# A change to a kernel

A Trainium2 kernel in raw Bass. Each change is traced through the code before it is run; then its result is given, and at the end why.

## The inputs

From the reference program:

~~~python
D_MODEL = 1024
BATCH = 1
SEQ = 256
DEPTH = 2
HEAD_DIM = 64
A_WIDTH = D_MODEL // 2
A_HEADS = A_WIDTH // HEAD_DIM
DILATED_BRANCHES = ((128, 1), (512, 4), (2048, 16))
BLOCK = 128
B_WIDTH = D_MODEL // 2
B_GROUPS = 4
B_GROUP_CH = B_WIDTH // B_GROUPS
CHUNK = 128
C_WIDTH = D_MODEL // 2
CONV_WIDTH = 31
D_WIDTH = D_MODEL // 2
D_HEADS = D_WIDTH // HEAD_DIM
N_BUCKETS = 32
MAX_DISTANCE = 2048
N_GROUPS = 4
EXPERTS_PER_GROUP = 4
N_EXPERTS = N_GROUPS * EXPERTS_PER_GROUP
EXPERT_TOP_K = 2
D_EXPERT = D_MODEL // 2
EPS = 1e-6
NEG = -1e30
N_EVEN = (DEPTH + 1) // 2
N_ODD = DEPTH // 2
DEPTH_2 = 1
GRID_W = 64
D_A = D_MODEL
A_BLOCKS = 16
A_BW = D_A // A_BLOCKS
CONV_W = 4
RG_C = 8.0
N_HEADS = 16
D_B = N_HEADS * HEAD_DIM
WIN_R = 8
WIN_C = 16
IN_SPLITS = (D_A, D_A, D_B, D_B, D_B, D_B, D_MODEL, D_MODEL)
IN_COLS = sum(IN_SPLITS)
_drawn_inputs = setup_inputs
def setup_inputs(seed=0):
    out = dict(first_inputs(seed))
    for name, value in second_inputs(seed + 1).items():
        if name != "x":
            out[name + "_2"] = value
    return out
def setup_inputs(seed=0):
    import zlib
    import numpy as np
    out = dict(_drawn_inputs(seed))
    spreads = {}
    factors = {'ev_gmlp_ln_g': 3.842,
     'ev_gmlp_ln_b': 8.0,
     'ev_b_s': 2.827,
     'od_b_dw': 7.937,
     'od_conv_ln_g': 2.678,
     'od_conv_ln_b': 8.0,
     'moe_b_group': 8.0,
     'moe_b_router': 8.0,
     'g_pre_2': 3.391,
     'b_r_f_2': 50.764,
     'b_i_f_2': 29.635,
     'b_r_b_2': 59.419,
     'b_i_b_2': 29.833,
     'rpb_2': 8.0,
     'g_final_2': 8.53,
     'conv_b_2': 4.234}
    for name, (base, spread) in spreads.items():
        noise = np.random.default_rng([zlib.crc32(name.encode()), seed]).standard_normal(out[name].shape)
        drawn = base * np.exp(spread * noise) if base else spread * noise
        out[name] = __import__('jax').numpy.asarray(drawn.astype(out[name].dtype))
    for name, factor in factors.items():
        out[name] = (out[name] * factor).astype(out[name].dtype)
    return out
~~~

## The kernel

This version passes the check below. Parts that the changes do not touch are left out, as marked.

~~~python
from contextlib import ExitStack
import numpy as np
import concourse.bass as bass
from concourse import mybir
F32 = mybir.dt.float32
BF16 = mybir.dt.bfloat16
I32 = mybir.dt.int32
ALU = mybir.AluOpType
ACT = mybir.ActivationFunctionType
AX = mybir.AxisListType.X
P = 128
D = 1024
KT = D // P
S = 256
# ... lines 15 to 91 left out
def program(nc, a, out):
    ctx = ExitStack()
    with ctx:
        named = {}
        def sem(name):
            if name not in named:
                named[name] = ctx.enter_context(nc.semaphore(name))
            return named[name]
# ... lines 100 to 119 left out
        rgc = sb("rgc", [P, 48])
# ... lines 121 to 124 left out
        ps = [ctx.enter_context(nc.psum_tensor(f"bank{n}", [P, 512], F32)) for n in range(8)]
        def at(kb, *shape):
            n = int(np.prod(shape))
            v = arena[:, int(kb * 256):int(kb * 256) + n]
            if len(shape) == 2:
                v = v.rearrange("p (a b) -> p a b", b=shape[1])
            if len(shape) == 3:
                v = v.rearrange("p (a b c) -> p a b c", b=shape[1], c=shape[2])
            return v
        xn = at(0, TT, D)
        hT = at(8, KT, S)
# ... lines 136 to 149 left out
        crs = at(56.5, S)
        e_sb, sp_sb, att_sb = at(57.5, 4, 384), at(69.5, 4, 384), at(66.5, 2, 384)
        neg_ge, neg_ones = at(82, P), at(82.5, P)
        gate_diag, logit_parts = at(44, D), at(48, S)
        rt = at(24, 1024)
        sel = rt[:, 960:980]
        is_slot = at(28, TT, 2, P)
        pick, pick_g = at(30, TT, P), at(31, TT, P)
        x_cur, g_cur, silu_g = at(56, KT, P), at(60, S), at(61, HW)
        x_squares, z_squares = at(16, TT, D), at(24, TT, D)
        hid, hidT, y_pair = at(64, HW), at(66, 4, P), at(68, D)
        o_w = [at(24, 4096), at(40, 4096), at(56, 4096)]
        o_hidT, o_silu = at(16, 4, S), at(20, 4, S)
        fn_bc = at(72, D)
        zbT = at(0, KT, S)
        xa_raw = at(36, KT, 3 + S)
        gaT = at(36, KT, S)
        xc = at(44.5, KT, S)
        gbT = at(44.5, KT, S)
        yaT = at(52.5, KT, S)
        rg_t, rg_ti, rg_root = ([at(66.5 + 2 * n + w, S) for w in range(2)] for n in range(3))
# ... lines 171 to 177 stand in the diff
        ge = kc[:, K_GE:K_GE + P]
        lt = kc[:, K_LT:K_LT + P]
        ones = kc[:, K_ONE:K_ONE + P]
        low_diag = kc[:, K_NEG:K_NEG + P]
        bias_dram = nc.dram_tensor("bias_rows_dram", (8, 384), F32, kind="Internal").ap()
        rpb_dram = nc.dram_tensor("rpb_rows_dram", (16, 7, P), F32, kind="Internal").ap()
        rpb_pad, rpb_back = at(67, 7, P), at(70.5, 7, P)
        gates_dram = nc.dram_tensor("gate_rows_dram", (3, D), F32, kind="Internal").ap()
        affine_dram = nc.dram_tensor("affine_rows_dram", (LAYERS, 2, D), F32, kind="Internal").ap()
        def by_row(v):
            return v.rearrange("p (a k) -> p k a", k=KT)
        def bc(ap, shape):
            return ap.to_broadcast(shape)
        loaded = [sem(f"ring_loaded{n}") for n in range(RING)]
        bank_full = [sem(f"bank_full{n}") for n in range(4)]
        bank_free = [sem(f"bank_free{n}") for n in range(4)]
        unit_done = sem("unit_done")
        dense = {}
        for name in ("ev0 ev1 ev2 ev4 ev3 mixA evo0 evo1 gateB "
                     "od0 od1 od2 od3 od4 odo0 odo1 gateD "
                     "in0 in1 in4 in6 in8 in2 in3 in10 in11 in12 in13 in5 in7 in9 "
# ... lines 199 to 233 left out
        beside_near = {0: "in3", 1: "in10", 2: "in11", 3: "in12", 4: "in13", 5: "in5", 6: "in7", 7: "in9",
# ... lines 235 to 249 left out
            def wait(self):
                self.eng.wait_ge(self.sem, self.n)
# ... lines 252 to 269 left out
        rows = [(0, rows_of(a["b_ada"]), 96), (96, rows_of(a["b_c_2"]), 24), (120, rows_of(a["c"]), 8)]
        place = CV_C2
        for name, n in (("c_2", 8), ("norm1_g", 16), ("norm2_g", 16), ("g_pre_2", 8), ("od_b_dw", 4),
                        ("od_conv_ln_g", 4), ("od_conv_ln_b", 4), ("conv_b_2", 8), ("b_r_f_2", 8),
                        ("b_i_f_2", 8), ("b_r_b_2", 8), ("b_i_b_2", 8), ("lam_f_2", 8), ("lam_b_2", 8)):
            rows.append((place, rows_of(a[name]), n))
            place += n
        assert place == CV_DW
        n_first = len(rows)
        for j in range(4):
            rows.append((2 * P + CONV * j, a["od_w_dw"][0, :, j * P:(j + 1) * P], CONV))
        rows.append((3 * P, rows_of(a["conv_w_2"][0]), 32))
        ready_rows = {"urgent": rows[0:3], "norms": rows[3:n_first], "taps": rows[n_first:]}
# ... lines 283 to 333 left out
        def _(pe):
# ... lines 335 to 350 left out
            def by_channel(name, rhs, halves=(0, 1), arrived=lambda k: None):
                if 0 in halves:
                    held[name] = weights()
                w = held[name]
                for b in halves:
                    k0 = bank_of(name, b)
                    for t in range(2):
                        c = (2 * b + t) * P
                        for k in range(KT):
                            if b == 0 and t == 0:
                                arrived(k)
                            mm = pe.matmul(ps[k0][:, t * S:(t + 1) * S], w[:, k, c:c + P], rhs[:, k, :],
                                           start=(k == 0), stop=(k == KT - 1))
                    mm.then_inc(unit_done if b else bank_full[k0], 1)
# ... lines 365 to 470 left out
            def turn_rows(which, blocks):
                rows_wait(pe, which)
                for n, rows in blocks:
                    mm = pe.transpose(ps[5][:, n * P:n * P + rows], stage[0:rows, n, :], ident[0:rows, 0:rows])
# ... lines 475 to 493 left out
            def scores(h):
# ... lines 495 to 499 left out
                p0 = 64 * (h % 2)
                q, k = qT[p0:p0 + 64, h // 2 % 4, :], kT[p0:p0 + 64, h // 2 % 4, :]
# ... lines 502 to 522 left out
            def stick_values(p):
                pe.wait_ge(sem("probsT_ready"), 8 + 2 * p + 2)
                bank = stick_bank(2 * p)
                outs = [bank[64 * half:64 * half + 64, 0:S] for half in range(2)]
                vs = [v_tok[:, :, 64 * (2 * p + half):64 * (2 * p + half) + 64] for half in range(2)]
                for half in range(2):
                    pe.matmul(outs[half], vs[half][:, 0, :], att_sb[:, half, 0:S], start=True, stop=True)
                for half in range(2):
                    mm = pe.matmul(outs[half][:, P:S], vs[half][:, 1, :], att_sb[:, half, S:S + P], start=False, stop=True,
# ... lines 532 to 543 left out
            def turn_near(h):
                n = 16 + h
                pe.wait_ge(sem("probs_ready"), n + 1)
                if h % 2:
                    pe.wait_ge(sem("probsT_ready"), n)
# ... lines 549 to 554 left out
            def pair_values(p):
                pe.wait_ge(sem("probsT_ready"), 16 + 2 * p + 2)
# ... lines 557 to 569 left out
            def values(n, h):
                pe.wait_ge(sem("probsT_ready"), n + 1)
# ... lines 572 to 576 left out
            def experts(layer):
# ... lines 578 to 582 left out
                for r in range(2):
                    for g in range(4):
                        state_there(2 * layer + 1)(4 * r + g)
                        mm = pe.matmul(ps[4][32 * g:32 * g + 32, 0:S], rw[:, 4 * r + g, :], hT[:, 4 * r + g, :],
# ... lines 587 to 645 left out
                def chunks(bank, lhs, k, m0, cut, n, start, stop):
                    s0 = (first + m0) % RING
                    for g in range(CHUNKS):
                        col, e = CHUNK * g, int(g >= n)
                        mm = pe.matmul(bank[col:col + CHUNK, :], lhs[:, k, col:col + CHUNK], ring[:, (s0 + e) % RING, cut],
                                       start=start, stop=stop, tile_position=(0, col))
                    return mm
                def gate_up(j, n):
                    pe.wait_ge(sem("x_cur_act"), j + (done + 1))
                    for bank, m0 in ((4, 0), (5, 2)):
                        landed(m0, j)
                        landed(m0 + 1, j)
                        for k in range(KT):
                            if bank == 4 and k == 4:
                                pe.wait_ge(sem("x_cur_dve"), j + (done + 1))
                            mm = chunks(ps[bank], x_cur, k, m0, slice(k * 512, k * 512 + 512), n,
# ... lines 662 to 694 left out
                def down(j, n):
                    pe.wait_ge(sem("hidT_ready"), j + (done + 1))
                    for half in range(2):
                        for f in range(4):
                            mm = chunks(ps[6 + half], hidT, f, 4,
                                        slice(f * D + half * 512, f * D + half * 512 + 512), n,
# ... lines 701 to 746 left out
            def late_experts(layer):
                with pe.Fori(0, LATE) as j:
                    there = pe.value_load(late[0:1, layer, 0, bass.ds(j, 1)], min_val=0, max_val=1)
                    with pe.If(there > 0):
                        for m, w in enumerate(o_w[:2]):
                            pe.wait_ge(sem(f"o_loaded{layer}{m}"), j * 16 + 16)
                            wv = w.rearrange("p (k c) -> p k c", c=512)
                            for c in range(4):
                                for k in range(KT):
                                    mm = pe.matmul(ps[2 * m + c // 2][:, (c % 2) * S:(c % 2) * S + S],
                                                   wv[:, k, c * P:(c + 1) * P], hT[:, k, :],
# ... lines 758 to 770 left out
            by_channel("ev0", hT, arrived=state_there(0))
            pe.wait_ge(sem("cv_ready"), 2)
            turn_rows("taps", ((2, 124), (3, 32)))
            by_channel("ev1", hT)
# ... lines 775 to 791 left out
            def beside_turn(h):
                if h < 2:
                    quarter_by_token("ev4", hT, 2 * h)
# ... lines 795 to 797 left out
                elif h < 5:
                    quarter_by_channel("ev3", hT, 2 * h - 6)
# ... lines 800 to 805 left out
            def beside_values(h):
                if h < 2:
                    quarter_by_token("ev4", hT, 2 * h + 1)
                elif h == 2:
                    group_main(1, (3,))
                elif h < 5:
                    if h == 3:
                        group_columns(1)
                    quarter_by_channel("ev3", hT, 2 * h - 5)
# ... lines 815 to 818 left out
            by_token("ev2", hT, first_dilated)
# ... lines 820 to 841 left out
            by_channel("od0", hT, arrived=state_there(2))
            by_channel("od1", hT)
            group_main(4)
            by_channel("od2", hT)
            group_columns(4)
            by_channel("od3", hT)
            group_main(5)
            def first_scores():
# ... lines 850 to 855 left out
                for ct in range(4):
                    mm = pe.matmul(ps[4][:, S:2 * S], ones, cacc[:, ct, :], start=(ct == 0), stop=(ct == 3))
                mm.then_inc(sem("conv_sums_full"), 1)
            by_token("od4", hT, first_scores)
# ... lines 860 to 867 left out
            for ct in range(4):
                mm = pe.matmul(ps[2][:, S:2 * S], ones, csq[:, ct, :], start=(ct == 0), stop=(ct == 3))
# ... lines 870 to 875 left out
            for part in (range(4, 8), range(4)):
                for b in range(TT):
                    k0 = bank_of("odo0", b)
                    for k in part:
                        if b == 0 and k >= 4:
                            pe.wait_ge(sem("o_taken"), 8 + 2 * (k - 3))
                        elif b == 0 and k == 0:
                            pe.wait_ge(sem("conv_ready"), 2)
                        mm = pe.matmul(ps[k0][:, :], oT[:, k, b * P:(b + 1) * P], w[:, k, :], start=(k == 4), stop=(k == 3))
                    if part[0] == 0:
                        mm.then_inc(unit_done if b else bank_full[k0], 1)
            by_token("odo1", oT, arrived=first_tile(3))
            group_main(6, (0, 1))
            turn_tile(3, 1)
            experts(1)
            state_turned(1)
            by_channel("in0", hT, arrived=state_there(4))
            by_channel("in1", hT)
            by_channel("in4", hT)
            last_columns()
            by_channel("in6", hT)
# ... lines 897 to 936 stand in the diff
                turn_near(h0)
                if p == 6:
                    pe.wait_ge(sem("ya_ready"), KT)
                by_channel(name, yaT if name.startswith("pa") else hT, (0,))
                turn_near(h1)
                if p < 7:
                    pair_scores(p + 1)
                by_channel(name, yaT if name.startswith("pa") else hT, (1,))
                if p == 4:
                    taken(pe, "in9")
                pair_values(p)
            def heads_there(k):
                if k in (0, 6, 7):
                    pe.wait_ge(sem("yb_ready"), (1, 2, 3)[(0, 6, 7).index(k)])
            def merged_there(b, k):
                if b == 0 and k % 2 == 0:
                    pe.wait_ge(sem("merged_ready"), k // 2 + 1)
            by_channel("pb0", oT, arrived=heads_there)
            by_channel("pb1", oT)
            by_token("wo0", gaT, arrived=merged_there)
            by_token("wo1", gaT)
        @block.scalar
        def _(act):
            step = Steps(act, "act_steps")
# ... lines 961 to 984 left out
            def normalise():
                root(small[:, RSTD:RSTD + 2], "ms_ready", "root_ready")
                act.wait_ge(sem("rstd_ready"), 1)
                act.activation(xn[:, 1, :], x[:, 1, :], ACT.Copy, scale=small[:, RSTD + 1:RSTD + 2])\
                   .then_inc(sem("xn_ready_act"), 1)
            def turned():
                act.wait_ge(sem("gain_ready"), 1)
                for b in (0, 2):
                    act.wait_ge(sem("turned"), b + 1)
                    for k in (2 * b, 2 * b + 1):
                        act.activation(hT[:, k, :], ps[b][:, (k % 2) * S:(k % 2 + 1) * S], ACT.Identity,
                                       bias=mod[:, k:k + 1], scale=gs[:, 0, 0, k:k + 1]).then_inc(sem("hT_act"), 1)
            def square_half(t, h, squares):
                act.activation(half_of(squares, t, h), half_of(x, t, h), ACT.Square, scale=1.0 / 32, accum_out=sq(t, h))\
                   .then_inc(sem("x_sum"), 1)
            def tile_root(t, no, last_sum):
                act.wait_ge(sem("pre_ready"), 2 * no + t + 1)
                act.activation(of_tile(ROOT, t), last_sum, ACT.Sqrt, bias=of_tile(PRE, t)).then_inc(sem("tile_root"), 1)
            def tile_out(r, t):
# ... lines 1004 to 1010 left out
                for k in range(4):
                    ins = act.activation(hT[:, k, t * P:(t + 1) * P], turned_bank(r, t, 0)[:, k * P:(k + 1) * P],
                                         ACT.Identity, bias=mod[:, sh + k:sh + k + 1], scale=gs[:, r, 0, k:k + 1])
                    if t == 1:
                        ins.then_inc(sem("hT_act"), 1)
            def second_tile(r):
# ... lines 1017 to 1022 left out
                act.activation(dst, src, ACT.Copy, scale=of_tile(INV, 1)).then_inc(sem("xn_act"), 1)
            def state_norm(r):
                no = r - 1
                for t in range(TT):
                    for h in range(2):
                        act.wait_ge(sem("x_half"), 4 * no + 2 * t + h + 1)
                        square_half(t, h, x_squares)
                        if r == 4:
                            act.wait_ge(sem("z_half"), 2 * t + h + 1)
                            act.activation(half_of(z_squares, t, h), half_of(xn, t, h), ACT.Square, scale=1.0 / 32,
# ... lines 1033 to 1048 left out
            def take(name, b, dst, func=ACT.Copy, scale=1.0):
                src, free = full_at(act, name, b)
                v = src[:, :].rearrange("p (a b) -> p a b", b=dst.shape[2]) if len(dst.shape) == 3 else src[:, :]
                act.activation(dst, v, func, scale=scale).then_inc(free, 1)
            def both(name, dst, func=ACT.Copy, scale=1.0):
                take(name, 0, dst[:, 0:2, :], func, scale)
                take(name, 1, dst[:, 2:4, :], func, scale)
# ... lines 1056 to 1059 left out
            def softmax_exp(kind):
# ... lines 1061 to 1065 left out
                for m in range(2):
# ... lines 1067 to 1069 left out
                    ins = act.activation(p[:, m * S:m * S + width[m]], p[:, m * S:m * S + width[m]], ACT.Exp,
                                         bias=small[:, c:c + 1], **kw)
# ... lines 1072 to 1074 left out
            def softplus_log(h):
# ... lines 1076 to 1079 left out
                act.activation(e_sb[:, b, :], e_sb[:, b, :], ACT.Ln, bias=1.0).then_inc(sem("log_ready"), 1)
            def stick_exp(h):
                act.wait_ge(sem("probsT_full"), 8 + h + 1)
                act.activation(att_sb[:, h % 2, :], stick_bank(h)[:, 0:384], ACT.Exp)\
                   .then_inc(sem("probsT_ready"), 1)
# ... lines 1085 to 1087 left out
            def turned_probs(n, width):
                act.wait_ge(sem("probsT_full"), n + 1)
                act.copy(prT[:, 0:width], ps[5][:, 0:width]).then_inc(sem("probsT_ready"), 1)
            def turned_near(h):
                n = 16 + h
                act.wait_ge(sem("probsT_full"), n + 1)
                act.copy(near_prT[h % 2], ps[5][:, :]).then_inc(sem("probsT_ready"), 1)
# ... lines 1095 to 1097 left out
            def head_out(n, h):
                act.wait_ge(sem("o_full"), n + 1)
                p0 = 64 * (h % 2)
                act.copy(oT[p0:p0 + 64, h // 2, :], ps[6 + n % 2][p0:p0 + 64, 0:S]).then_inc(sem("o_taken"), 1)
            def early_diagonals(name):
# ... lines 1103 to 1105 left out
                for k in range(KT):
                    ins = act.activation(gate_diag[:, k * P:(k + 1) * P], ident, ACT.Copy,
                                         scale=mod[:, c0 + k:c0 + k + 1])
# ... lines 1109 to 1112 left out
            def experts(layer):
# ... lines 1114 to 1123 left out
                def tokens_taken(j):
                    sh = (24, 72)[layer]
                    act.wait_ge(sem("gather_full"), 2 * j + (2 * done + 1))
                    for k in range(4):
                        ins = act.activation(x_cur[:, k, :], ps[6][:, k * P:(k + 1) * P], ACT.Identity,
                                             bias=mod[:, sh + k:sh + k + 1],
                                             scale=gs[:, 2 * layer + 1, 0, k:k + 1])
# ... lines 1131 to 1178 left out
            act.activation(rgt[:, 0:16], rgt[:, 0:16], ACT.Exp, scale=-1.0).then_inc(sem("setup_ready"), 1)
            take("ev0", 0, qT[:, 0:2, :], scale=0.125)
# ... lines 1181 to 1229 left out
            both("od1", glT, ACT.Tanh, 0.5)
            group_copy(4)
            act.preload_act_table_set("natural_log_exp_and_others")
            both("od2", qT, scale=0.125)
# ... lines 1234 to 1242 left out
            for p in range(4):
# ... lines 1244 to 1252 left out
                if p == 2:
# ... lines 1254 to 1256 left out
                    act.activation(crs, crs, ACT.Exp, scale=-0.5).then_inc(sem("root_ready"), 1)
            act.wait_ge(sem("conv_steps"), 3)
            for ct in range(4):
                ins = act.activation(oT[:, ct, :], cacc[:, ct, :], ACT.Silu,
                                     bias=cv[:, CV_LNB + ct:CV_LNB + ct + 1], scale=cv[:, CV_LNG + ct:CV_LNG + ct + 1])
# ... lines 1262 to 1266 left out
            act.preload_act_table(ACT.Sqrt)
            some = late_flag(1)
            state_norm(4)
            go_on(1, some)
            for t in range(TT):
                tile_out(4, t)
            root(small[:, RSTD:RSTD + 2], "ms_ready", "root_ready", 4)
            for i, name in enumerate(("in0", "in1")):
                for b in range(2):
                    c = 4 * i + 2 * b
                    take(name, b, xa_raw[:, c:c + 2, 2:2 + S])
            both("in4", qT, scale=0.125)
            both("in6", kT)
            tokens("in8", v_tok)
            def half_tanh(name, dst, signal=None):
                for b in range(2):
                    if signal is None:
                        take(name, b, dst[:, 2 * b:2 * b + 2, :], ACT.Tanh, 0.5)
                        continue
                    src, _ = full_at(act, name, b)
                    act.activation(dst[:, 2 * b:2 * b + 2, :], src[:, :].rearrange("p (a b) -> p a b", b=S),
                                   ACT.Tanh, scale=0.5).then_inc(sem(signal), 1)
            def recurrence(ct, way):
                n = 2 * ct + way
                act.wait_ge(sem("rg_gates_full"), n + 1)
                if ct:
# ... lines 1293 to 1300 stand in the diff
                step(act.activation(rg_decay[way], t, ACT.Exp, scale=rgt[:, c:c + 1], bias=rgt[:, c:c + 1]))
                step(act.activation(t, t, ACT.Tanh, scale=rgc[:, c:c + 1], bias=rgc[:, c:c + 1]))
            def recurrence_roots():
                step.wait()
                for way in range(2):
                    act.activation(rg_root[way], rg_t[way], ACT.Sqrt).then_inc(sem("rg_root_ready"), 1)
            def evict(name):
                if name in ("in2", "in3"):
                    i = int(name[2:]) - 2
                    half_tanh(name, yaT[:, 4 * i:4 * i + 4, :], "z_tanh")
                if name in ("in10", "in11"):
                    i = int(name[2:]) - 10
                    half_tanh(name, zbT[:, 4 * i:4 * i + 4, :], "z_tanh")
                if name in ("in12", "in13"):
                    i = int(name[2:]) - 12
                    half_tanh(name, gaT[:, 4 * i:4 * i + 4, :])
                if name == "in5":
                    act.wait_ge(sem("scores_full"), 16 + 8)
                    both("in5", qT, scale=0.125)
                if name == "in7":
                    both("in7", kT)
                if name == "in9":
                    act.wait_ge(sem("o_full"), 16 + 8)
                    tokens("in9", v_tok)
                if name in ("in14", "in15"):
                    act.wait_ge(sem("ya_ready"), KT)
                    i = int(name[2:]) - 14
                    half_tanh(name, gbT[:, 4 * i:4 * i + 4, :])
            act.wait_ge(sem("rgc_ready"), 1)
            head[0] = 16
            for half in range(2):
                softmax_exp("near")
            for p in range(8):
# ... lines 1334 to 1357 stand in the diff
            act.preload_act_table(ACT.Sqrt)
            no = 4
            for n, (t, h) in enumerate(((0, 0), (1, 0), (0, 1))):
                act.wait_ge(sem("x_half"), 4 * no + n + 1)
                square_half(t, h, x_squares)
            act.wait_ge(sem("x_sum"), 4 * no + 3)
            tile_root(0, no, sq(0, 1))
            act.wait_ge(sem("x_half"), 4 * no + 4)
            square_half(1, 1, x_squares)
            act.wait_ge(sem("x_sum"), 4 * no + 4)
            tile_root(1, no, sq(1, 1))
            act.wait_ge(sem("tile_inv"), 2 * no + 2)
            act.activation(xg[:, 0:512], xg[:, 0:512], ACT.Copy, scale=of_tile(INV, 1)).then_inc(sem("out_1_act"), 1)
            act.wait_ge(sem("out_1_act"), 1)
            act.dma_start(out.rearrange("b (t p) d -> p (b t) d", p=P)[:, 1, 0:512], xg[:, 0:512])\
               .then_inc(sem("out_sent"), 16)
        @block.vector
        def _(dve):
            step = Steps(dve, "dve_steps")
            def stt(out_, in0, scalar, in1, op0, op1):
                return dve.scalar_tensor_tensor(out_, in0, scalar, in1, op0, op1)
# ... lines 1379 to 1395 left out
            def turned():
                dve.wait_ge(sem("gain_ready"), 1)
                for b in (1, 3):
                    dve.wait_ge(sem("turned"), b + 1)
                    for k in (2 * b, 2 * b + 1):
                        dve.tensor_scalar(hT[:, k, :], ps[b][:, (k % 2) * S:(k % 2 + 1) * S],
                                          gs[:, 0, 0, k:k + 1], mod[:, k:k + 1], ALU.mult, ALU.add)\
                           .then_inc(sem("hT_dve"), 1)
            def tile_out(r, t):
# ... lines 1405 to 1411 left out
                for k in range(4, 8):
                    ins = dve.tensor_scalar(hT[:, k, t * P:(t + 1) * P],
# ... lines 1414 to 1509 left out
            def modulate(n):
# ... lines 1511 to 1514 left out
                for k in (2 * (n % 4), 2 * (n % 4) + 1):
                    scale = c_rep[:, 0, k, 0:1]
                    if k == 0:
                        ins = dve.tensor_scalar(part, w[:, 0, :], scale, None, ALU.mult)
                    else:
# ... lines 1520 to 1523 left out
                        ins = stt(part, w[:, k % 2, :], scale, part, ALU.mult, ALU.add)
# ... lines 1525 to 1527 left out
            def modulate_short(n):
# ... lines 1529 to 1532 left out
                for k in range(KT):
                    scale = c_rep[:, 1, k, 0:1]
                    if k == 0:
                        ins = dve.tensor_scalar(part, w[:, 0, :], scale, None, ALU.mult)
                    else:
                        step.wait()
                        ins = stt(part, w[:, k, :], scale, part, ALU.mult, ALU.add)
# ... lines 1540 to 1553 left out
            def take(name, b, dst, scale=1.0):
                src, free = full_at(dve, name, b)
                v = src[:, :].rearrange("p (a b) -> p a b", b=dst.shape[2]) if len(dst.shape) == 3 else src[:, :]
                dve.tensor_scalar(dst, v, scale, None, ALU.mult).then_inc(free, 1)
            def add_mixed(name, half, b, tmp):
                n, cols_ = dense[name], slice(half * 512, half * 512 + 512)
# ... lines 1560 to 1566 left out
            def score_max(kind, ahead=0):
# ... lines 1568 to 1574 left out
                def backwards(v, rows, n):
                    return bass.AP(v.tensor, v.offset + n - 1, [list(v.ap[0]), [n, rows], [-1, n]])
                def by_row(v, n):
                    return v.rearrange("p (r n) -> p r n", n=n)
                if kind == "dilated":
                    both = ((slice(0, S), S, backwards(bias_a[:, h, :], 1, S)),
                            (slice(S, S + P), P, backwards(bias_a[:, h, 0:P], 1, P)))
                else:
                    nb = bias_n[:, (h // 2) % 2, h % 2, :]
                    both = ((slice(0, S), GRID, backwards(nb[:, 2 * GRID:], 4, GRID)),
                            (slice(S, 2 * S), GRID, backwards(nb, 4, GRID)))
                for m, (cut, n_row, bias) in enumerate(both):
                    step(ttr(by_row(p[:, cut], n_row), by_row(bank[:, cut], n_row), bias, ALU.add, ALU.max, -3e38,
# ... lines 1588 to 1591 left out
            def score_probs(kind):
# ... lines 1593 to 1596 left out
                cuts = (slice(0, S), slice(S, S + P) if kind == "dilated" else slice(S, 2 * S))
# ... lines 1598 to 1761 left out
            def experts(layer):
# ... lines 1763 to 1768 left out
                def of_pair(v, j):
                    cols_ = slice(2 * j, 2 * j + 2) if isinstance(j, int) else bass.ds(2 * j, 2)
# ... lines 1771 to 1821 left out
            def late_experts(layer):
                with dve.Fori(0, LATE) as j:
                    there = dve.value_load(late[0:1, layer, 0, bass.ds(j, 1)], min_val=0, max_val=1)
                    with dve.If(there > 0):
# ... lines 1826 to 1837 left out
                        for t in range(TT):
                            for half in range(2):
                                cut = slice(half * 512, half * 512 + 512)
                                stt(ada_part[:, :], ps[4 + 2 * t + half][:, :], small[:, 50 + t:51 + t],
                                    gate_bc[:, cut], ALU.mult, ALU.mult).then_inc(sem(f"o_steps{layer}"), 1)
                                dve.wait_ge(sem(f"o_steps{layer}"), j * 10 + (n + 1))
                                ins = dve.tensor_tensor(x[:, t, cut], x[:, t, cut], ada_part[:, :], ALU.add)
# ... lines 1845 to 1868 left out
            e, s_, s2 = rgt[:, 0:16], at(86, 16), at(86.25, 16)
            two_sp = rgc[:, 0:16]
            dve.wait_ge(sem("setup_ready"), 3)
            step(dve.tensor_scalar(s_, e, 2.0, None, ALU.add))
            step.wait()
            step(dve.reciprocal(s_, s_))
            step.wait()
            step(dve.tensor_tensor(s_, s_, e, ALU.mult))
            step.wait()
            step(dve.tensor_tensor(s2, s_, s_, ALU.mult))
# ... lines 1879 to 1886 left out
            step(stt(two_sp, two_sp, 4.0, s_, ALU.mult, ALU.mult))
# ... lines 1888 to 1893 left out
            dve.tensor_scalar(rgc[:, 16:48], cv[:, CV_RF:CV_RF + 32], 0.5, None, ALU.mult)\
# ... lines 1895 to 1999 left out
            def taps(two, lo, hi):
                for j in range(lo, hi):
                    for ct in (two, two + 1):
                        w = cv[:, CV_DW + CONV * ct + j:CV_DW + CONV * ct + j + 1]
                        if j == 0:
                            ins = dve.tensor_scalar(cacc[:, ct, :], hcT[:, ct, 0:S], w,
                                                    cv[:, CV_BDW + ct:CV_BDW + ct + 1], ALU.mult, ALU.add)
                        else:
                            dve.wait_ge(step.sem, step.n - (1 if j > lo else 0))
                            ins = stt(cacc[:, ct, :], hcT[:, ct, j:j + S], w, cacc[:, ct, :], ALU.mult, ALU.add)
# ... lines 2010 to 2066 left out
            for j in range(4):
                for ct in range(KT):
                    w = cv[:, CV_CW2 + 8 * j + ct:CV_CW2 + 8 * j + ct + 1]
                    if j == 0:
                        ins = dve.tensor_scalar(xc[:, ct, :], xa_raw[:, ct, 0:S], w,
                                                cv[:, CV_CB2 + ct:CV_CB2 + ct + 1], ALU.mult, ALU.add)
                    else:
                        if ct == 0:
                            step.wait()
                        ins = stt(xc[:, ct, :], xa_raw[:, ct, j:j + S], w, xc[:, ct, :], ALU.mult, ALU.add)
                    if j < 3 or ct < KT - 1:
                        step(ins)
            ins.then_inc(sem("xc_ready"), 1)
# ... lines 2080 to 2086 left out
            def recurrence(ct, way):
                n = 2 * ct + way
                t_i, root, u, h_f, h_b, decay = rg_ti[way], rg_root[way], rg_u, rg_hf, rg_hb, rg_decay[way]
                dve.wait_ge(sem("rg_root_ready"), n + 1)
                step(stt(t_i, t_i, 1.0, xc[:, ct, :], ALU.add, ALU.mult))
                step(stt(root, decay, 1.0, root, ALU.add, ALU.mult))
                step.wait()
                dve.tensor_tensor(u, root, t_i, ALU.mult).then_inc(sem("rg_u_ready"), 1)
                dve.wait_ge(sem("rg_u_ready"), n + 1)
                def way_of(v):
                    if way == 0:
                        return v
                    return bass.AP(v.tensor, v.offset + S - 1, [list(v.ap[0]), [-1, S]])
                dve.tensor_tensor_scan(way_of(h_b if way else h_f), way_of(decay), way_of(u), 0.0,
                                       ALU.mult, ALU.add).then_inc(sem("rg_scanned"), 1)
                dve.wait_ge(sem("rg_scanned"), n + 1)
                if way:
                    taken(dve, "in2" if ct < 4 else "in3")
                    step(dve.tensor_tensor(h_f, h_f, h_b, ALU.add))
                    step.wait()
                    stt(yaT[:, ct, :], h_f, 0.25, yaT[:, ct, :], ALU.mult, ALU.mult).then_inc(sem("ya_ready"), 1)
# ... lines 2108 to 2119 left out
            def scan_pair(ct):
                recurrence(ct, 0)
                recurrence(ct, 1)
            def gated(name, i, g, last):
                for b in range(2):
                    src, free = full_at(dve, name, b)
                    v = src[:, :].rearrange("p (a b) -> p a b", b=S)
                    gv_ = g[:, 4 * i + 2 * b:4 * i + 2 * b + 2, :]
                    stt(gv_, gv_, 1.0, v, ALU.add, ALU.mult).then_inc(free, 1)
                    if last:
                        n = dense[name]
                        dve.wait_ge(bank_free[2 * (n % 2) + b], n // 2 + 1)
                        m = gaT[:, 4 * i + 2 * b:4 * i + 2 * b + 2, :]
                        dve.tensor_tensor(m, m, gv_, ALU.add).then_inc(sem("merged_ready"), 1)
            def times_gate(lo, hi):
                dve.wait_ge(sem("o_taken"), 16 + 2 * hi)
                stt(oT[:, lo:hi, :], oT[:, lo:hi, :], 0.5, zbT[:, lo:hi, :], ALU.mult, ALU.mult)\
                   .then_inc(sem("yb_ready"), 1)
            def silus(i, dst, first):
                for b in range(2):
                    silu(f"in{i}", b, dst[:, first % 8 + 2 * b:first % 8 + 2 * b + 2, :], first // 2 + b)
            near_pair(0)
            for p in range(8):
                if 1 <= p <= 4:
# ... lines 2144 to 2153 stand in the diff
                taken(dve, f"in{12 + i}")
            gated("pa0", 0, gaT, False)
            for i in range(2):
                taken(dve, f"in{10 + i}")
            times_gate(0, 6)
            times_gate(6, 7)
            gated("pa1", 1, gaT, False)
            times_gate(7, 8)
            taken(dve, "pa1")
            for i in range(2):
                taken(dve, f"in{14 + i}")
                gated(f"pb{i}", i, gbT, True)
            dve.wait_ge(sem("gate_rows_loaded"), 48)
            step.wait()
            no, tmp = 4, (pr[:, 0, :], pr[:, 1, :])
            def times_gain(h):
                dve.wait_ge(sem("x_half"), 4 * no + 2 + 2 * h)
                return dve.tensor_tensor(xg[:, h * 512:h * 512 + 512], half_of(x, 1, h), gf_bc[:, h * 512:h * 512 + 512],
                                         ALU.mult)
            for b in range(TT):
                add_mixed("wo0", 0, b, tmp)
            for t in range(TT):
# ... lines 2176 to 2190 left out
        def _(pool):
            step = Steps(pool, "pool_steps")
            sent = Steps(pool, "pool_sent", 16)
            def load_router(layer):
                with nc.allow_non_contiguous_dma(reason="rows of four logits"):
# ... lines 2196 to 2247 left out
                    expert = pool.value_load(which, min_val=0, max_val=EXPERTS - 1)
                    for m, w in enumerate((a["moe_w_gate"], a["moe_w_up"], a["moe_w_down"])):
                        order = "e (k p) c -> p (e k) c" if m == 2 else "e (p k) c -> p (e k) c"
                        src = w[layer][bass.ds(expert, 1)].rearrange(order, p=P)
                        pool.dma_start(o_w[m].rearrange("p (k c) -> p k c", c=src.shape[2]), src)\
                            .then_inc(sem(f"o_loaded{layer}{m}"), 16)
                there = pool.value_load(late[0:1, layer, 0, 0:1], min_val=0, max_val=1)
                with pool.If(there > 0):
                    load(0)
                with pool.Fori(1, LATE) as j:
                    there = pool.value_load(late[0:1, layer, 0, bass.ds(j, 1)], min_val=0, max_val=1)
                    with pool.If(there > 0):
                        pool.wait_ge(sem(f"o_y_taken{layer}"), j)
                        load(j)
            def load_bias(pair):
                with nc.allow_non_contiguous_dma(reason="one row per query"):
                    for half, h in ((0, 0), (0, 1), (1, 0), (1, 1)):
                        src = bass.AP(rpb_dram.tensor, (2 * pair + h) * 7 * P + (1 - half) * P + 1,
                                      [[1, GRID], [P, 6], [1, GRID]])
                        dst = bias_n[64 * half:64 * half + 64, pair % 2, h, :].rearrange("p (i c) -> p i c", c=GRID)
                        pool.dma_start(dst, src).then_inc(sem(f"bias_n_loaded{pair % 2}"), 16)
# ... lines 2269 to 2277 stand in the diff
            pool.wait_ge(sem("ada_ready"), 12)
            step(pool.memset(rpb_pad[0:16, :, :], 0.0))
            step.wait()
            with nc.allow_non_contiguous_dma(reason="short rows"):
                sent(pool.dma_start(rpb_pad[0:16, :, 48:79], a["rpb_2"][0, :, 4:11, :]))
            sent.wait()
            turned_row = bass.AP(rpb_pad.tensor, rpb_pad.offset + P - 1, [[rpb_pad.ap[0][0], 16], [P, 7], [-1, P]])
            step(pool.tensor_copy(rpb_back[0:16, :, :], turned_row))
            step.wait()
            pool.dma_start(rpb_dram, rpb_back[0:16, :, :]).then_inc(sem("rpb_sent"), 16)
            pool.wait_ge(sem("rpb_sent"), 16)
            pool.wait_ge(sem("rb_used"), 1)
            load_router(1)
# ... lines 2291 to 2303 stand in the diff
                if h % 2 == 0:
                    pool.wait_ge(sem("max_ready"), 8 + h + 2)
                    load_bias(h // 2 + 2)
# ... lines 2307 to 2312 stand in the diff
        "moe_w_down", "final_norm_g", "c_2", "g_pre_2", "w_c_2", "b_c_2", "w_in_2", "conv_w_2", "conv_b_2",
        "w_r_f_2", "b_r_f_2", "w_i_f_2", "b_i_f_2", "lam_f_2", "w_r_b_2", "b_r_b_2", "w_i_b_2", "b_i_b_2",
        "lam_b_2", "rpb_2", "w_pa_2", "w_pb_2", "w_o_2", "g_final_2"]
def kernel(**inputs):
    import concourse.bacc as bacc
    from concourse.bass_utils import run_bass_kernel_spmd
    nc = bacc.Bacc("TRN2", target_bir_lowering=False, num_devices=1)
    main, early, onehot = tables()
    arrays = {name: np.ascontiguousarray(inputs[name]) for name in _INS}
    arrays |= {"k_main": main, "k_early": early, "k_onehot": onehot}
    sent, aps = {}, {}
    for name, v in arrays.items():
        sent[f"in_{name}"] = v
        aps[name] = nc.dram_tensor(f"in_{name}", v.shape, mybir.dt.from_np(v.dtype), kind="ExternalInput").ap()
    out = nc.dram_tensor("out_0", (1, S, D), F32, kind="ExternalOutput").ap()
    program(nc, aps, out)
    r = run_bass_kernel_spmd(nc, [sent], core_ids=[0])
    return r.results[0]["out_0"]
~~~

## The check

Each version is built for the chip and then run in the instruction-level simulator with its race detector on. The run must end, and the outputs must be finite and agree with the reference within bounds. A version can fail by a data race, a semaphore race, a deadlock, NaN or inf, wrong values, a read of memory that it has not written, or a refusal by the build. The simulator fills memory that was never written with NaN and refuses most reads of bytes that still belong to an earlier tile. The race detector takes semaphore waits and drains, with what follows from them, as order. Queue order serves between TensorE's matmuls and transposes, except in the row-tile case below; on another engine it does not order a compute instruction's write after an earlier compute instruction's read, whatever the distance. It also counts as data races, when nothing orders them, two engines on one PSUM bank and 32-partition quadrant, reads included; two matmuls from different row tiles of one tiling mode into one bank and quadrant; and two Pool instructions in which different Q7 cores both read or both write the same 16 partitions, the cores being counted from each operand's start partition. A wait on an engine's compute instruction covers its earlier compute instructions. Most reads of SBUF or PSUM bytes last written under another tensor's name are refused, padding included.

## Change 1, to the kernel above

~~~diff
--- before.py
+++ after.py
@@ -171,7 +171,8 @@
         rg_u, rg_hf, rg_hb = (at(kb, S) for kb in (72.5, 73.5, 74.5))
         rg_decay = [at(82 + w, S) for w in range(2)]
         bias_n = at(76, 2, 2, 6 * GRID)
-        rg_w = at(84, 2, 4, P)
+        rg_w = at(84, 2, 4, 64)
+        xc_turned = at(86, 2, S)
         gf_bc = at(24, D)
         xg = at(28, D)
         ident = kc[:, K_ID:K_ID + P]
@@ -897,40 +898,50 @@
             by_token("in8", hT)
             for name in ("in4", "in6", "in8"):
                 taken(pe, name)
-            def recurrence_gates(ct, way):
-                n = 2 * ct + way
-                if n:
-                    pe.wait_ge(sem("rg_gates_taken"), n)
+            def recurrence_gates(ct):
+                buf = ct % 2
+                if ct:
+                    pe.wait_ge(sem("rg_gates_taken"), 2 * ct)
                 else:
                     pe.wait_ge(sem("xc_ready"), 1)
-                pe.wait_ge(sem(f"rg_w_loaded{ct % 2}"), 16 * 8 * (ct // 2 + 1))
-                for g in range(2):
-                    mm = pe.matmul(ps[4][:, g * S:(g + 1) * S], rg_w[:, ct % 2, 2 * way + g, :], xc[:, ct, :],
-                                   start=True, stop=True)
-                mm.then_inc(sem("rg_gates_full"), 1)
+                pe.wait_ge(sem("probsT_ready"), 16 + ct + 1)
+                pe.wait_ge(sem(f"rg_w_loaded{buf}"), 16 * 8 * (ct // 2 + 1))
+                pe.wait_ge(sem(f"xc_turned_loaded{buf}"), 16 * 2 * (ct // 2 + 1))
+                low, high = slice(0, 64), slice(64, P)
+                for way in range(2):
+                    cols = slice(way * S, way * S + S)
+                    for rows, outs in ((low, low), (high, high)):
+                        pe.matmul(ps[4][outs, cols], rg_w[rows, buf, 2 * way, :], xc[rows, ct, :],
+                                  start=True, stop=True)
+                    for rows, outs in ((high, low), (low, high)):
+                        mm = pe.matmul(ps[5][outs, cols], rg_w[rows, buf, 2 * way + 1, :], xc_turned[rows, buf, :],
+                                       start=True, stop=True)
+                        if outs == high:
+                            mm.then_inc(sem("rg_gates_full"), 1)
             def second_scores():
                 for name in ("in5", "in7"):
                     taken(pe, name)
                 pair_scores(4)
-                recurrence_gates(7, 0)
+                recurrence_gates(7)
             pair_scores(0)
             by_channel("in2", hT)
             for p in range(4):
                 h0, h1 = 2 * p, 2 * p + 1
                 turn_near(h0)
-                recurrence_gates(h0, 0)
-                by_channel(beside_near[h0], hT)
+                by_channel(beside_near[h0], hT, (0,))
+                recurrence_gates(h0)
+                by_channel(beside_near[h0], hT, (1,))
+                pe.wait_ge(sem("rg_gates_taken"), 2 * h0 + 2)
                 turn_near(h1)
-                recurrence_gates(h0, 1)
                 if p < 3:
                     pair_scores(p + 1)
                     by_channel(beside_near[h1], hT, (0,))
-                    recurrence_gates(h1, 0)
+                    recurrence_gates(h1)
                     by_channel(beside_near[h1], hT, (1,))
                 else:
                     by_token("in9", hT, second_scores)
+                pe.wait_ge(sem("rg_gates_taken"), 2 * h1 + 2)
                 pair_values(p)
-                recurrence_gates(h1, 1)
             for p in range(4, 8):
                 h0, h1 = 2 * p, 2 * p + 1
                 name = beside_near[h0]
@@ -1293,8 +1304,8 @@
                     act.wait_ge(sem("rg_scanned"), n - 1)
                 t, t_i = rg_t[way], rg_ti[way]
                 hr, hi = 16 + 16 * way + ct, 24 + 16 * way + ct
-                step(act.activation(t, ps[4][:, 0:S], ACT.Tanh, scale=0.5, bias=rgc[:, hr:hr + 1]))
-                act.activation(t_i, ps[4][:, S:2 * S], ACT.Tanh, scale=0.5, bias=rgc[:, hi:hi + 1])\
+                step(act.activation(t, ps[4][:, way * S:way * S + S], ACT.Tanh, scale=0.5, bias=rgc[:, hr:hr + 1]))
+                act.activation(t_i, ps[5][:, way * S:way * S + S], ACT.Tanh, scale=0.5, bias=rgc[:, hi:hi + 1])\
                    .then_inc(sem("rg_gates_taken"), 1)
                 step.wait()
                 c = 8 * way + ct
@@ -1334,24 +1345,27 @@
                 h0, h1 = 2 * p, 2 * p + 1
                 turned_near(h0)
                 if p < 4:
-                    recurrence(h0, 0)
                     evict(beside_near[h0 - 1] if p else "in2")
+                    for way in range(2):
+                        recurrence(h0, way)
+                    recurrence_roots()
                 turned_near(h1)
                 if p < 4:
-                    recurrence(h0, 1)
+                    evict(beside_near[h0])
+                if p == 3:
+                    for way in range(2):
+                        recurrence(h1, way)
                     recurrence_roots()
-                    evict(beside_near[h0])
                 if p < 7:
                     for m in range(2):
                         softmax_exp("near")
-                if p < 4:
-                    recurrence(h1, 0)
+                if p < 3:
+                    for way in range(2):
+                        recurrence(h1, way)
+                    recurrence_roots()
                 if p in (5, 6):
                     evict(beside_near[h0 - 2])
                 pair_out(p)
-                if p < 4:
-                    recurrence(h1, 1)
-                    recurrence_roots()
                 if p == 3:
                     evict("in9")
             act.dma_start(gf_bc, a["g_final_2"].partition_broadcast(P)).then_inc(sem("last_gains_loaded"), 16)
@@ -2144,10 +2158,10 @@
                     scan_pair(2 * p - 1)
                 if p < 2:
                     silus((2, 10)[p], (yaT, zbT)[p], 8 * p)
+                if p < 4:
+                    scan_pair(2 * p)
                 if p < 7:
                     near_pair(p + 1)
-                if p < 4:
-                    scan_pair(2 * p)
                 if p < 2:
                     silus((3, 11)[p], (yaT, zbT)[p], 8 * p + 4)
             for i in range(2):
@@ -2269,9 +2283,13 @@
             def load_gates(ct):
                 for s_, name in enumerate(("w_r_f_2", "w_i_f_2", "w_r_b_2", "w_i_b_2")):
                     for half in range(2):
-                        cut = slice(64 * half, 64 * half + 64)
-                        pool.dma_start(rg_w[cut, ct % 2, s_, cut], a[name][0, 2 * ct + half])\
+                        p0 = 64 * (half if s_ % 2 == 0 else 1 - half)
+                        pool.dma_start(rg_w[p0:p0 + 64, ct % 2, s_, :], a[name][0, 2 * ct + half])\
                             .then_inc(sem(f"rg_w_loaded{ct % 2}"), 16)
+            def turn_channels(ct):
+                for p0 in (0, 64):
+                    pool.dma_start(xc_turned[p0:p0 + 64, ct % 2, :], xc[64 - p0:P - p0, ct, :])\
+                        .then_inc(sem(f"xc_turned_loaded{ct % 2}"), 16)
             pool.wait_ge(sem("ada_ready"), 8)
             broadcast_gate(0, mod[:, 16:24])
             affine_by_row(0)
@@ -2291,13 +2309,14 @@
             overflow(0)
             pool.wait_ge(sem("ada_ready"), 20)
             broadcast_gate(1, mod[:, 64:72])
-            step(pool.memset(rg_w[:, :, :, :], 0.0))
-            step.wait()
             for n in range(2):
                 load_bias(n)
                 load_gates(n)
             affine_by_row(1)
             overflow(1)
+            pool.wait_ge(sem("xc_ready"), 1)
+            for n in range(2):
+                turn_channels(n)
             pool.wait_ge(sem("half_gate_ready"), 1)
             broadcast_gate(2, half_gate[:, :])
             for h in range(12):
@@ -2307,6 +2326,7 @@
                 if h < KT - 2:
                     pool.wait_ge(sem("rg_gates_full"), 2 * h + 2)
                     load_gates(h + 2)
+                    turn_channels(h + 2)
 _INS = ["x", "c", "rel_bias", "norm1_g", "norm2_g", "w_ada", "b_ada", "ev_w_in", "ev_w_out", "ev_gmlp_ln_g",
         "ev_gmlp_ln_b", "ev_w_s", "ev_b_s", "od_w_in", "od_w_out", "od_w_dw", "od_b_dw", "od_conv_ln_g",
         "od_conv_ln_b", "moe_w_group", "moe_b_group", "moe_w_router", "moe_b_router", "moe_w_gate", "moe_w_up",
~~~

### Trace

1. Hunks in order.
   - Arena: `rg_w` shrinks from `[2,4,P]` to `[2,4,64]` at 84; new `xc_turned = at(86, 2, S)`.
   - PE: `recurrence_gates(ct)` does both ways with 64-row tiles into `ps[4]` (r gates) and `ps[5]` (i gates). It waits on `rg_gates_taken`, `probsT_ready`, `rg_w_loaded*` and `xc_turned_loaded*`, and increments `rg_gates_full`. The calls are placed anew in the p loop, with two new waits on `rg_gates_taken`.
   - ACT `recurrence`: reads `ps[4]` and `ps[5]` at columns `way * S`.
   - ACT main loop: both ways of one ct back to back, with evictions moved.
   - DVE loop: `scan_pair(2 * p)` moves ahead of `near_pair(p + 1)`.
   - Pool: `load_gates` places 64x64 blocks, `turn_channels` is added, the memset of `rg_w` is removed, and a wait on `xc_ready` is added.

2. Arena. `at(kb)` starts at kb*256 floats. `rg_w` has 2*4*64 = 512 floats, so it covers 84 to 86. `xc_turned` has 512 floats and covers 86 to 88. Together they fill the old `rg_w` range. The DVE scratch `s_`, `s2` at 86 and 86.25 belongs to the setup, and `turn_channels` writes only after `xc_ready`, which DVE increments after that setup code. All of these are views of `arena`, so the name does not change. This closes.

3. Is an unwritten byte read now that the memset is gone? For each `s_`, `load_gates` writes halves 0 and 1 into p0 = 0 and 64, all 64 columns, so every element of `rg_w[:, buf]` arrives. That is 4*2 DMAs at 16, equal to the waited `16 * 8 * (ct // 2 + 1)`. `turn_channels` issues 2 DMAs, equal to `16 * 2 * (ct // 2 + 1)`. No zero padding is read any more. Closed.

4. Values. For r gates, half 0 sits at rows 0:64, with rhs `xc[0:64]` and output low; half 1 likewise high. For i gates, half 0 sits at p0 = 64. `xc_turned[64:128]` is `xc[0:64]` (64-p0 = 0 to P-p0 = 64), and `(high, low)` sends it to the low output. Half 1 sits at p0 = 0 with `xc[64:128]` and goes to high. Each gate reaches its own channels. Index `2 * way` is w_r and `2 * way + 1` is w_i. Correct.

5. Row tiles. Do two row tiles meet in one bank and quadrant? `ps[4][low]` is written only from low rows, and `ps[4][high]` from high rows. `ps[5][low]` is written only from high rows, and `ps[5][high]` from low rows. Both ways repeat the same mapping. Each output is one matmul with `start=True`; as the Trainium skill's PSUM page says, this clears bits and not data, so way 1 leaves way 0's columns intact. Closed.

6. Sharing `ps[5]` with the near transposes. `turned_near(h)` raises `probsT_ready` to 16+h+1. `recurrence_gates(ct)` waits for 16+ct+1 and runs after `turn_near(ct)`. For ct=0 it waits for 17, for ct=3 for 20, for ct=7 (inside `second_scores`) for 24. The other way round, PE waits for `rg_gates_taken` 2*h0+2 before `turn_near(h1)` and 2*h1+2 before `pair_values(p)`, ahead of the next `turn_near`. ACT's gate reads are therefore done before each transpose. Closed.

7. The two ways inside one call. Old code waited for `rg_gates_taken >= n` before each way, so ACT had finished with bank 4 before PE wrote again. The new code waits once, `pe.wait_ge(sem("rg_gates_taken"), 2 * ct)`, and then runs the way loop. In it `if outs == high: mm.then_inc(sem("rg_gates_full"), 1)` fires once per way. For ct=0:
   - way 0: ps[4][low, 0:256], ps[4][high, 0:256], ps[5][low, 0:256], ps[5][high, 0:256] with the increment, so `rg_gates_full` = 1.
   - way 1: ps[4][low, 256:512] and so on, with no wait in between; its last matmul makes the count 2.

   ACT runs `recurrence(0, 0)` with n = 0: `act.wait_ge(sem("rg_gates_full"), n + 1)` passes at 1. `if ct:` is false. It then reads `ps[4][:, 0:S]` across all four quadrants.

   Does anything order PE's way 1 matmul into `ps[4]` against this read? PE issues it straight after the increment, and the count of 1 covers only the way 0 instructions and earlier ones. ACT's preceding work is `turned_near(0)` (`probsT_full`) and `evict("in2")`, whose dense unit PE issued before the p loop; neither can imply way 1. The PE wait for `rg_gates_taken` 2*h0+2 comes later. Nothing orders the pair.

8. Do the disjoint columns save it? Both column halves lie in one 2 KiB bank: 512 floats, with columns 0:256 and 256:512. The PSUM page of the Trainium skill says that a TensorE write and a ScalarE read on one bank and quadrant collide even at disjoint columns. The check counts that pair as a race. The same happens with `t_i`, which reads `ps[5][:, 0:S]` while way 1 writes `ps[5][:, S:2S]`.

9. Middle and last trips. For ct=3, PE starts at `rg_gates_taken` 6; ACT's way 0 read needs `rg_gates_full` 7 and `rg_scanned` 5, while way 1 raises the count to 8. For ct=7, way 0 needs 15 and way 1 gives 16. The scan waits concern DVE work on earlier ways, so neither orders way 1's matmuls. Each call has the hazard.

10. Deadlock. For p=0, PE does `turn_near(0)`, in3 half 0, gates(0), in3 half 1, then waits for `rg_gates_taken` 2. ACT does `turned_near(0)`, evicts in2, then both recurrences, which need counts 1 and 2; both arrive. DVE's `scan_pair(0)` needs only the two roots ACT issues next, and precedes `near_pair(1)`. For gates(1), ACT waits for `rg_scanned` 1 and 2, already produced by `scan_pair(0)`. PE then waits for 4, which ACT delivers before `pair_out(0)`. At p=3 ACT runs recurrence(7) before `softmax_exp`, while PE issues gates(7) inside in9 and waits for 16 afterwards. No cycle appears in the printed lines.

11. Pool reuse. `turn_channels(h + 2)` and `load_gates(h + 2)` follow a wait for `rg_gates_full` 2*h+2, which is both ways of h, so the buffers of the same parity are free. First loads come after `xc_ready`. Closed.

12. Weighing. Layout, values, counts and the handover of `ps[5]` close. What remains is the missing order between PE's way 1 writes and ACT's way 0 reads in banks 4 and 5. It is present from ct=0 and independent of timing for a detector that takes semaphores as order. The forecast is a data race of the PSUM bank kind, first on `ps[4]` in `recurrence_gates(0)` against `recurrence(0, 0)`.

Verdict before the run: it fails with a data race (chance of passing: 4 in 100).

### Result

The version failed with a data race.

~~~text
PsumBankConflict: PSUM bank conflict (core 0): Activation READ(bank4) and the earlier PE WRITE(bank4) both use PSUM bank 4, partitions 0-31, and nothing orders them: the earlier instruction is PE instruction #3002 and engine Activation is only synchronized with PE instructions through #3001.
Prior Instruction I-2793 :  PE Matmult out=[dt.float32@bank4_set+256:[[512, 64], [1, 256]]] in=[dt.float32@arena_set+11392:[[22528, 64], [1, 256]], dt.float32@arena_set+21632:[[22528, 64], [1, 64]]] start_tensor_calc=True stop_tensor_calc=True tile_size=(64, 64) tile_position=(0, 0) 
Current Instruction I-4179 : ACT Activation wait:S[rg_gates_full]>=1 out=[dt.float32@arena_set+17024:[[22528, 128], [1, 256]]] in=[dt.float32@bank4_set:[[512, 128], [1, 256]], dt.float32@rgc_set+16:[[48, 128], [1, 1]], 0.5, 0] func=ActivationFunctionType.Tanh  update:S[act_steps]++1
~~~

## Trying a fix

Steps 7 and 8 found this: PE #3002 is the way 1 write at `bank4_set+256`, and `rg_gates_full` >= 1 orders ACT's read of bank 4 only through #3001. ACT must wait for both ways; its wait line cures banks 4 and 5, every `ct`, together.

~~~diff
--- before.py
+++ after.py
@@ -1300,5 +1300,5 @@
             def recurrence(ct, way):
                 n = 2 * ct + way
-                act.wait_ge(sem("rg_gates_full"), n + 1)
+                act.wait_ge(sem("rg_gates_full"), 2 * ct + 2)
                 if ct:
                     act.wait_ge(sem("rg_scanned"), n - 1)
~~~

A count of `2 * ct + 2` comes from the last matmul of the call, so both ways' writes precede every ACT read, and PE's next call waits for `rg_gates_taken` `2 * ct`. No new deadlock arises, since PE issues way 1 without waiting for ACT after way 0. Counts stay unchanged. The remaining risk is a second fault in the moved calls, the bank 5 handover or left-out lines that this early race hid. Chance of passing: 85 in 100.

The patched version passed the check.

The pass confirms that one changed threshold orders both ways before ACT's reads, and that the moved calls neither deadlock nor race in the simulator; the patched version was not run on a chip. It cures the fault and gives up the overlap of ACT's way 0 reads with PE's way 1 matmuls. "ACT must wait for both ways" is too strong: a PE wait for `rg_gates_taken` between the ways would order them too.

## Why change 1 failed

The rule is in the check and on the Trainium skill's PSUM page: bank and quadrant count, not columns. That page measured TensorE writes against ScalarE reads at disjoint columns raising `PSUM_COLLISION`, with wrong data read, so a chip would be harmed when the two overlap; this kernel's overlap was not run. Before the change, PE's wait for `rg_gates_taken` before each way but the first protected these lines.

The trace in hindsight. Steps 7 and 8 decided it.

Step 10 is false where it says that `scan_pair(0)` "needs only the two roots": DVE's `recurrence(ct, 1)` also calls `taken(dve, "in2" if ct < 4 else "in3")`. Step 11 is false where it says that the first loads come after `xc_ready`: that holds for `turn_channels(0)` and `turn_channels(1)`, but Pool issues `load_gates(0)` and `load_gates(1)` before that wait.

Step 8's second pair, in `ps[5]`, and step 9's later trips were not reported, since the run stopped at the first; the same repaired wait covers them. The pass settles, for the simulator, the points of steps 3, 4, 6, 10 and 11 about padding, values, the handover of `ps[5]`, deadlock and buffer reuse. Step 10 rested partly on left-out lines, such as those of `bank_of`, `taken` and `near_pair`.

To carry over. When a change issues several matmul groups into one PSUM bank after a single wait, check that the reader's semaphore threshold covers the last group that shares its bank and quadrant, not just the group whose columns it reads, or that the later groups wait until the reader has finished.
